# A change to a kernel

A Trainium2 kernel in raw Bass for eight cores. Each change is traced through the code before it is run; then its result is given, and at the end why.

## The inputs

From the reference program:

~~~python
D_MODEL = 1024
BATCH = 32
SEQ = 2048
DEPTH = 2
N_MIXERS = 2
N_MEM = 256
HG_HEADS = 8
HG_DK = D_MODEL // HG_HEADS
HG_DV = D_MODEL // HG_HEADS
D_MIX = HG_HEADS * HG_DV
HG_CHUNK = 16
CONV_WIDTH = 3
XA_HEADS = 4
XA_DH = 128
D_XA = XA_HEADS * XA_DH
D_IN = 4 * D_MIX + D_XA
D_CAT = D_MIX + D_XA
N_HGRN = (DEPTH + 1) // 2
N_CONV = DEPTH // 2
DN_ALPHA = (2 * DEPTH) ** 0.25
DN_BETA = (8 * DEPTH) ** -0.25
LN_EPS = 1e-5
RMS_EPS = 1e-5
kernel_name = "hgrn2_shortconv_memxattn_deepnorm_hybrid"
def setup_inputs(seed: int = 0) -> dict:
    key = jax.random.key(seed)
    ks = jax.random.split(key, 14)
    f32 = jnp.float32
    x = jax.random.normal(ks[0], (BATCH, SEQ, D_MODEL), f32)
    mem = jax.random.normal(ks[1], (BATCH, N_MEM, D_MODEL), f32)
    w_in = jax.random.normal(ks[2], (DEPTH, D_MODEL, D_IN), f32) * D_MODEL ** -0.5
    w_out = jax.random.normal(ks[3], (DEPTH, D_CAT, D_MODEL), f32) * (D_CAT ** -0.5 * DN_BETA)
    ln_g = 1.0 + 0.02 * jax.random.normal(ks[4], (DEPTH, D_MODEL), f32)
    ln_b = 0.02 * jax.random.normal(ks[5], (DEPTH, D_MODEL), f32)
    hgrn_lb_logits = 0.1 * jax.random.normal(ks[6], (N_HGRN + 1, D_MIX), f32)
    hgrn_norm_w = 1.0 + 0.02 * jax.random.normal(ks[7], (N_HGRN, HG_DV), f32)
    conv_w = jax.random.normal(ks[8], (N_CONV, CONV_WIDTH, D_MIX), f32) * CONV_WIDTH ** -0.5
    mem_ln_g = 1.0 + 0.02 * jax.random.normal(ks[9], (D_MODEL,), f32)
    mem_ln_b = 0.02 * jax.random.normal(ks[10], (D_MODEL,), f32)
    w_mem_kv = jax.random.normal(ks[11], (D_MODEL, 2 * D_XA), f32) * D_MODEL ** -0.5
    return {"x": x, "mem": mem, "w_in": w_in, "w_out": w_out, "ln_g": ln_g, "ln_b": ln_b,
            "hgrn_lb_logits": hgrn_lb_logits, "hgrn_norm_w": hgrn_norm_w, "conv_w": conv_w,
            "mem_ln_g": mem_ln_g, "mem_ln_b": mem_ln_b, "w_mem_kv": w_mem_kv}
~~~

## The kernel

This version passes the check below. Parts that the changes do not touch are left out, as marked.

~~~python
import numpy as np
from contextlib import ExitStack
import concourse.bass as bass
import concourse.mybir as mybir
from concourse.bass_utils import run_bass_kernel_spmd
F32 = mybir.dt.float32
BF16 = mybir.dt.bfloat16
AF = mybir.ActivationFunctionType
ALU = mybir.AluOpType
D = 1024
DIN = 4608
NMEM = 256
ST = 512
# ... lines 14 to 17 left out
NCORES = 8
RING = "ABCD"
BANKS = RING + "EFGH"
NPARTS = 9
NRES = 3
CAT_SLOTS = {"h": 12, "x0": 5, "c": 11, "x1": 5}
# ... lines 24 to 27 left out
    def wait_ge(self, sem, value):
        if value > self.met.get(sem.name, 0):
            self.eng.wait_ge(sem, value)
            self.met[sem.name] = value
class Fills:
# ... lines 33 to 37 left out
    def next(self, bank, name):
        if bank is None:
            bank = RING[self.turn % len(RING)]
            self.turn += 1
        self.bank[name] = bank
        self.number[name] = self.count[bank]
        self.count[bank] += 1
        return bank, self.number[name]
SEMS = (
# ... lines 47 to 53 stand in the diff
       "halo_in", "halo_out", "cv0", "cv1", "cv2", "mgate", "conv",
       "xden", "lnst", "lnag", "lneps", "lnrstd", "lnc", "lnout", "xbb"]
)
class Kernel:
    def __init__(self, nc, es, nseq, slen):
        self.nc, self.nseq, self.slen = nc, nseq, slen
        self.nsub = slen // ST
        self.nsb = nseq * self.nsub
        self.nunits = 8 * self.nsb
        self.nsteps = self.nunits + 18
        self.sem = {n: es.enter_context(nc.semaphore(n)) for n in SEMS}
        self.fills = Fills()
        self.part_no = {}
# ... lines 67 to 82 stand in the diff
                self.tile_of_step[s] = len(self.tile_no)
                self.tile_no[self.out_tile(s)] = len(self.tile_no)
# ... lines 85 to 97 stand in the diff
            self.stage_turn.append(turns[t])
            last[t] = f
        self.stage_last = last
        self.loads_of, self.backs_of = {}, {}
# ... lines 102 to 115 stand in the diff
                loads, layer = loads + (l != layer), l
                self.wo_loads[l, sb] = loads
    def has_unit(self, u):
        return 0 <= u < self.nunits
    def memory_read(self, s):
        it, j = divmod(s, 8)
        l, sb, h = (1, it - 2, j) if j < 4 else (0, it, j - 4)
        return (l, sb, h) if 0 <= sb < self.nsb else None
    def out_tile(self, s):
        it, j = divmod(s, 8)
        l, sb, tt = (1, it - 3, j + 2) if j < 2 else (0, it - 1, j - 2) if j < 6 else (1, it - 2, j - 6)
# ... lines 127 to 163 stand in the diff
        return self.sem[f"part{self.part_no[part] % NPARTS}"], 16 * self.loads_of[part]
    def written_back(self, part):
        return self.sem[f"back{self.part_no[part] % NPARTS}"], 16 * self.backs_of[part]
    def full(self, *name):
        f = self.fills
        return self.sem["full_" + f.bank[name]], f.number[name] + 1
# ... lines 170 to 182 left out
def io_tensors(k):
    nc, nt = k.nc, k.nseq * k.slen
    k.x_d = nc.dram_tensor("x", [nt, D], F32, kind="ExternalInput").ap()
    k.xt_d = nc.dram_tensor("xt", [8, 128, nt], F32, kind="ExternalInput").ap()
    k.mem_d = nc.dram_tensor("mem", [k.nseq * NMEM, D], F32, kind="ExternalInput").ap()
# ... lines 188 to 194 left out
    k.mg_d = nc.dram_tensor("mem_ln_g", [1, D], F32, kind="ExternalInput").ap()
    k.mb_d = nc.dram_tensor("mem_ln_b", [1, D], F32, kind="ExternalInput").ap()
# ... lines 197 to 199 left out
    k.woutB = nc.dram_tensor("woutB", [2, 12, 128, D], BF16, kind="Internal").ap()
    k.wkvB = nc.dram_tensor("wkvB", [8, 128, D], BF16, kind="Internal").ap()
    k.x1_d = nc.dram_tensor("x1", [nt, D], F32, kind="Internal").ap()
def weight_rows(part):
    if part[0] == "o":
        return part
    if part[0] in ("k", "w"):
        return "kv", 0, part[2] + (4 if part[0] == "w" else 0)
    l, u, a = part
    return "in", l, 32 + u % 8 if a == 4 else 4 * (u % 8) + a
def weights_f32(k, part):
    kind, l, row = weight_rows(part)
    return k.wout_d[l, row, :, :] if kind == "o" else k.wkv_d[row, :, :] if kind == "kv" else k.win_d[l, row, :, :]
def weights_bf16(k, part):
    kind, l, row = weight_rows(part)
    return k.woutB[l, row, :, :] if kind == "o" else k.wkvB[row, :, :] if kind == "kv" else k.winB[l, row, :, :]
def tiles(k, es):
# ... lines 217 to 220 left out
    k.lng = [k.sb(es, f"lng{l}", [128, D], F32) for l in range(2)]
    k.lnb = [k.sb(es, f"lnb{l}", [128, D], F32) for l in range(2)]
# ... lines 223 to 230 left out
    k.mlg = k.sb(es, "mlg", [128, D], F32)
    k.mlb = k.sb(es, "mlb", [128, D], F32)
    k.mt = k.sb(es, "mt", [128, D], F32)
    k.mtb = k.sb(es, "mtb", [128, D], BF16)
# ... lines 235 to 237 left out
    k.wp = [k.sb(es, f"wp{i}", [128, 8, 128], BF16) for i in range(NPARTS)]
    k.xTa = [k.sb(es, f"xTa{i}", [128, 8, ST], BF16) for i in range(2)]
# ... lines 240 to 243 left out
    k.halo = k.sb(es, "halo", [128, 8, 2], F32)
    k.lnst = [k.sb(es, f"lnst{i}", [128, 2, 6], F32) for i in range(2)]
    k.lnmv = [k.sb(es, f"lnmv{i}", [128, 6], F32) for i in range(2)]
    k.wo = k.sb(es, "wo", [128, 2, 12, ST], BF16)
    k.xTb = k.sb(es, "xTb", [128, 8, ST], BF16)
# ... lines 249 to 255 stand in the diff
    k.Dt = k.sb(es, "Dt", [128, ST], F32)
    k.En = k.sb(es, "En", [128, ST], F32)
    k.rs = k.sb(es, "rs", [128, ST], F32)
    k.gf = [k.sb(es, f"gf{i}", [128, ST], F32) for i in range(2)]
    k.vb = [k.sb(es, f"vb{i}", [128, ST], BF16) for i in range(2)]
# ... lines 261 to 276 left out
def projection(part):
    if part[0] in ("k", "w"):
        return part
    l, u, a = part
    if a == 4:
        return ("xq", l, u // 8, u % 8)
    return (("zq", "zf", "v", "zg"), ("za", "zb", "zc", "zs"))[l][a], u
def tensor_program(k, pe):
    T, S, F = k.nc.tensor, k.sem, k.fills
# ... lines 286 to 288 left out
        return k.bank[b], S["full_" + b]
    def weights(part):
        pe.wait_ge(*k.ready(part))
        return k.wp[k.part_no[part] % NPARTS]
    def project(part, xT):
# ... lines 294 to 299 stand in the diff
        p, full = open_bank(None, *projection(part))
        wp = weights(part)
        for c in range(4):
            cs = slice(c * 128, (c + 1) * 128)
            for kc in range(8):
                mm = T.matmul(p[:, cs], lhsT=xT[:, kc, cs], rhs=wp[:, kc, :], start=(kc == 0), stop=(kc == 7))
        mm.then_inc(full, 1)
    def memory_transposes(sq, mc):
        p, full = open_bank("E", "mt", sq, mc)
        pe.wait_ge(S["ident"], 1)
        pe.wait_ge(S["mtb"], 2 * sq + mc + 1)
        pb = p[:].bitcast(BF16).rearrange("p (k t) -> p k t", k=8)
        for kc in range(8):
            mm = T.transpose(out=pb[:, kc, :], in_=k.mtb[:, kc * 128:(kc + 1) * 128], identity=k.ident[:])
        mm.then_inc(full, 1)
    def memory_keys(part):
        p, full = open_bank(None, *part)
        wp = weights(part)
        pe.wait_ge(*k.drained("mt", part[1], 1))
        for kc in range(8):
            mm = T.matmul(p[:, 0:256], lhsT=wp[:, kc, :], rhs=k.memT[:, kc, :], start=(kc == 0), stop=(kc == 7))
        mm.then_inc(full, 1)
    def memory_values(part):
        p, full = open_bank(None, *part)
        wp = weights(part)
        pe.wait_ge(*k.drained("mt", part[1], 1))
        for mc in range(2):
            cs = slice(mc * 128, (mc + 1) * 128)
            for kc in range(8):
                mm = T.matmul(p[:, cs], lhsT=k.memT[:, kc, cs], rhs=wp[:, kc, :], start=(kc == 0), stop=(kc == 7))
        mm.then_inc(full, 1)
    def unit_scores(u):
        p, full = open_bank("E", "kt", u)
        pe.wait_ge(S["ktb"], u + 1)
        pb = p[:].bitcast(BF16)
        for c in range(4):
            cs = slice(c * 128, (c + 1) * 128)
            mm = T.transpose(out=pb[:, cs], in_=k.ktb[:, cs], identity=k.ident[:])
        mm.then_inc(full, 1)
        p, full = open_bank("F", "sc", u)
        pe.wait_ge(S["qtb"], u + 1)
        for c in range(4):
            cs = slice(c * 128, (c + 1) * 128)
            mm = T.matmul(p[:, cs], lhsT=k.ktb[:, cs], rhs=k.qtb[u % 2][:, cs], start=True, stop=True)
        mm.then_inc(full, 1)
    def unit_state(u):
        p, full = open_bank("G", "ds", u)
        pe.wait_ge(*k.drained("kt", u))
        pe.wait_ge(*k.drained("v", u))
        for c in range(4):
            cs = slice(c * 128, (c + 1) * 128)
            mm = T.matmul(p[:, cs], lhsT=k.ktok[:, cs], rhs=k.vb[u % 2][:, cs], start=True, stop=True)
        mm.then_inc(full, 1)
    def unit_out(u):
        p, full = open_bank("H", "o", u)
        pe.wait_ge(*k.drained("sc", u))
        pe.wait_ge(S["ub"], 4 * u + 4)
        for c in range(4):
            cs = slice(c * 128, (c + 1) * 128)
# ... lines 359 to 363 left out
        p, full = open_bank("G", "ss", u)
        pe.wait_ge(S["sq"], u + 1)
        T.matmul(p[:], lhsT=k.ones[:], rhs=k.sqb[:], start=True, stop=True).then_inc(full, 1)
    def read_scores(l, sb, h):
        pe.wait_ge(*k.drained("xq", l, sb, h))
        pe.wait_ge(*k.drained("k", sb // k.nsub, h))
        for mc, b in enumerate("FG"):
            p, full = open_bank(b, "xs", l, sb, h, mc)
            T.matmul(p[:], lhsT=k.KT[sb // k.nsub % 2][:, h, mc * 128:(mc + 1) * 128], rhs=k.qx[:], start=True, stop=True).then_inc(full, 1)
    def read_values(l, sb, h):
        E = (k.E0, k.E1)
        p, full = open_bank("E", "xv", l, sb, h)
        pe.wait_ge(*k.drained("w", sb // k.nsub, h))
        for mc in range(2):
            pe.wait_ge(*k.drained("xs", l, sb, h, mc))
            mm = T.matmul(p[:], lhsT=k.VV[sb // k.nsub % 2][:, mc, h * 128:(h + 1) * 128], rhs=E[mc][:], start=(mc == 0), stop=(mc == 1))
        mm.then_inc(full, 1)
        p, full = open_bank("F", "xd", l, sb, h)
        for mc in range(2):
            mm = T.matmul(p[:], lhsT=k.ones[:], rhs=E[mc][:], start=(mc == 0), stop=(mc == 1))
        mm.then_inc(full, 1)
    def out_half(l, sb, tt, half):
# ... lines 386 to 393 stand in the diff
        mm.then_inc(full, 1)
    def transposes(sb, tt):
        p, full = open_bank("E", "yt", sb, tt)
        pe.wait_ge(S["xbb"], 4 * sb + tt + 1)
        pb = p[:].bitcast(BF16).rearrange("p (k t) -> p k t", k=8)
        for kc in range(8):
            mm = T.transpose(out=pb[:, kc, :], in_=k.xbb[tt][:, kc * 128:(kc + 1) * 128], identity=k.ident[:])
        mm.then_inc(full, 1)
    for s in range(k.nsteps):
        it, j = divmod(s, 8)
        u, v = s, s - 14
        unit, ends, conv = k.has_unit(u), k.has_unit(u - 1), k.has_unit(v)
# ... lines 406 to 413 stand in the diff
            project((0, u, 1), xT)
        if fresh:
            transposes(it - 1, 1)
        if unit:
            project((0, u, 0), xT)
        if ends:
            unit_scores(u - 1)
        if unit:
            project((0, u, 3), xT)
        if fresh:
            transposes(it - 1, 2)
        if ends:
            unit_state(u - 1)
        if unit:
            project_rows((0, u, 2), xT)
        if fresh:
# ... lines 430 to 443 stand in the diff
        if tile:
            out_half(*tile, 0)
        if read:
            read_scores(*read)
        if tile:
# ... lines 449 to 455 left out
        if read:
            read_values(*read)
        if ends:
            unit_square_sums(u - 1)
        if conv:
# ... lines 461 to 466 stand in the diff
    A.activation(out=k.lbp[:, 0, :], in_=k.lbl[:, 1, :], func=AF.Sigmoid).then_inc(S["lbsig"], 1)
    def memory_norm(sq, mc):
        act.wait_ge(S["mneg"], 2 * sq + mc + 1)
        A.activation(out=k.mt[:], in_=k.mt[:], func=AF.Identity, scale=k.mmv[:, 2:3], bias=k.mmv[:, 3:4]).then_inc(S["mnorm"], 1)
    def memory_columns(sq, mc):
        if sq >= 1:
            act.wait_ge(*k.full("w", sq - 1, 3))
        act.wait_ge(*k.full("mt", sq, mc))
        pb = k.psum("mt", sq, mc)[:].bitcast(BF16).rearrange("p (k t) -> p k t", k=8)
        A.copy(out=k.memT[:, :, mc * 128:(mc + 1) * 128], in_=pb).then_inc(k.drain("mt", sq, mc), 1)
    def memory_keys(part):
        kind, sq, h = part
        if sq >= 2:
            act.wait_ge(*k.full("xs", 1, k.nsub * (sq - 1) - 1, h, 1))
        act.wait_ge(*k.full(*part))
        A.copy(out=k.KT[sq % 2][:, h, :], in_=k.psum(*part)[:, 0:256]).then_inc(k.drain(*part), 1)
    def memory_values(part):
        kind, sq, h = part
        if sq >= 2:
            act.wait_ge(*k.full("xv", 1, k.nsub * (sq - 1) - 1, h))
        act.wait_ge(*k.full(*part))
        A.copy(out=k.VV[sq % 2][:, :, h * 128:(h + 1) * 128], in_=k.psum(*part)[:, 0:256].rearrange("p (m f) -> p m f", m=2)).then_inc(k.drain(*part), 1)
# ... lines 489 to 556 left out
    def row_cast(l, sb, tt):
        if sb >= 1:
            act.wait_ge(*k.full("yt", sb - 1, tt))
        n = k.tile_no[l, sb, tt]
        act.wait_ge(S["lnout"], n + 1)
        A.copy(out=k.xbb[tt][:], in_=k.xres[n % NRES][:]).then_inc(S["xbb"], 1)
# ... lines 563 to 574 left out
        A.activation(out=k.sg[:], in_=k.psum("zs", v)[:], func=AF.Silu).then_inc(k.drain("zs", v), 1)
    def conv_tap2(v):
        c = v % 8
        act.wait_ge(S["convw"], 16)
        act.wait_ge(S["conv"], v)
# ... lines 580 to 594 stand in the diff
            unit_gate(u)
            unit_log(u)
# ... lines 597 to 617 stand in the diff
            conv_a(v)
        if read:
            read_den(*read)
        if k.has_unit(u - 1):
            unit_rms(u - 1)
        if k.has_unit(v):
# ... lines 624 to 626 left out
def vector_program(k, dve):
    V, S = k.nc.vector, k.sem
# ... lines 629 to 631 left out
    def memory_stats(sq, mc):
        n = 2 * sq + mc
        dve.wait_ge(S["mem_in"], 16 * (n + 1))
        dve.wait_ge(S["mnorm"], n)
        for hf in range(2):
            V.bn_stats(out=k.mstat[:, hf, :], in_=k.mt[:, hf * 512:(hf + 1) * 512]).then_inc(S["mstat"], 1)
        dve.wait_ge(S["mstat"], 2 * n + 2)
        V.bn_aggr(out=k.mmv[:, 0:2], in_=k.mstat[:].rearrange("p a b -> p (a b)")).then_inc(S["mvar"], 1)
        dve.wait_ge(S["mvar"], 2 * n + 1)
        V.tensor_scalar(out=k.mmv[:, 1:2], in0=k.mmv[:, 1:2], scalar1=LN_EPS, scalar2=None, op0=ALU.add).then_inc(S["mvar"], 1)
    def memory_shift(sq, mc):
        n = 2 * sq + mc
        dve.wait_ge(S["mrstd"], n + 1)
        V.scalar_tensor_tensor(out=k.mmv[:, 3:4], in0=k.mmv[:, 0:1], scalar=-1.0, in1=k.mmv[:, 2:3], op0=ALU.mult, op1=ALU.mult).then_inc(S["mneg"], 1)
    def memory_affine(sq, mc):
        n = 2 * sq + mc
        dve.wait_ge(S["mnorm"], n + 1)
        dve.wait_ge(S["affine"], 32)
        V.tensor_tensor(out=k.mt[:], in0=k.mt[:], in1=k.mlg[:], op=ALU.mult).then_inc(S["mscale"], 1)
        dve.wait_ge(S["mscale"], n + 1)
        if n >= 1:
            dve.wait_ge(*k.full("mt", (n - 1) // 2, (n - 1) % 2))
        V.tensor_tensor(out=k.mtb[:], in0=k.mt[:], in1=k.mlb[:], op=ALU.add).then_inc(S["mtb"], 1)
    memory_stats(0, 0)
    dve.wait_ge(S["lbsig"], 1)
    V.tensor_scalar(out=k.lbp[:, 0, :], in0=k.lbp[:, 0, :], scalar1=-0.5, scalar2=0.5, op0=ALU.mult, op1=ALU.add).then_inc(S["lbp"], 1)
    dve.wait_ge(S["lbp"], 1)
    V.tensor_scalar(out=k.lbp[:, 1, :], in0=k.lbp[:, 0, :], scalar1=-1.0, scalar2=1.0, op0=ALU.mult, op1=ALU.add).then_inc(S["lbp"], 1)
# ... lines 660 to 668 stand in the diff
        return u // 8 % k.nsub == 0
    def closes(u):
        return u // 8 % k.nsub == k.nsub - 1
    def feature_major(sb, tt):
        if sb >= 1:
# ... lines 674 to 688 left out
    def unit_state(u):
        dg, W, ds = k.dg[u % 2], k.W[u % 8], k.psum("ds", u)
        dve.wait_ge(S["dgx"], u + 1)
        for c in range(4):
            cs = slice(c * 128, (c + 1) * 128)
            if c > 0:
                dve.wait_ge(S["state"], 3 * u + c)
            elif u >= 8:
# ... lines 697 to 702 left out
            else:
                V.scalar_tensor_tensor(out=W[:], in0=W[:], scalar=dg[:, 4 + c:5 + c], in1=ds[:, cs], op0=ALU.mult, op1=ALU.add).then_inc(S["state"] if c < 3 else k.drain("ds", u), 1)
    def unit_scan(u):
# ... lines 706 to 709 left out
        V.tensor_tensor_scan(out=k.lf[:], data0=onesb, data1=k.lf[:], initial=0.0 if begins(u) else k.bcar[:, h:h + 1], op0=ALU.mult, op1=ALU.add).then_inc(S["scan"], 1)
# ... lines 711 to 724 left out
    def unit_keys(u):
# ... lines 726 to 729 left out
        V.scalar_tensor_tensor(out=k.ktb[:], in0=k.thf[:], scalar=-1.0, in1=k.En[:], op0=ALU.add, op1=ALU.mult).then_inc(S["ktb"], 1)
# ... lines 731 to 735 left out
    def unit_out(u):
# ... lines 737 to 741 left out
        old = u - CAT_SLOTS["h"]
        if old >= 0:
            dve.wait_ge(*k.full("y", 0, old // 8, 3, 1))
        dve.wait_ge(S["sq"], u + 1)
        V.scalar_tensor_tensor(out=k.cat("h", u), in0=k.psum("o", u)[:], scalar=k.normw[:, 0:1], in1=k.rs[:], op0=ALU.mult, op1=ALU.mult).then_inc(k.drain("o", u), 1)
    def read_out(l, sb, h):
# ... lines 748 to 750 left out
        old = n - CAT_SLOTS[kind]
        if old >= 0:
            dve.wait_ge(*k.full("y", l, old // 4, 3, 1))
        V.tensor_tensor(out=k.cat(kind, n), in0=k.psum("xv", l, sb, h)[:], in1=k.rden[:], op=ALU.mult).then_inc(k.drain("xv", l, sb, h), 1)
    def residual(l, sb, tt):
        n = k.tile_no[l, sb, tt]
        xr, st, mv = k.xres[n % NRES], k.lnst[n % 2], k.lnmv[n % 2]
        dve.wait_ge(S[f"x_res{n % NRES}"], 16 * (n // NRES + 1))
        for half in range(2):
            name, hs = ("y", l, sb, tt, half), slice(half * 512, (half + 1) * 512)
            dve.wait_ge(*k.full(*name))
            V.scalar_tensor_tensor(out=xr[:, hs], in0=xr[:, hs], scalar=ALPHA, in1=k.psum(*name)[:], op0=ALU.mult, op1=ALU.add).then_inc(k.drain(*name), 1)
            dve.wait_ge(*k.drained(*name))
            V.bn_stats(out=st[:, half, :], in_=xr[:, hs]).then_inc(S["lnst"], 1)
# ... lines 765 to 767 left out
        V.tensor_scalar(out=mv[:, 1:2], in0=mv[:, 1:2], scalar1=LN_EPS, scalar2=None, op0=ALU.add).then_inc(S["lneps"], 1)
    def normalise(l, sb, tt):
        n = k.tile_no[l, sb, tt]
        xr, mv = k.xres[n % NRES], k.lnmv[n % 2]
        dve.wait_ge(S[f"lng{l}"], 32)
        V.scalar_tensor_tensor(out=xr[:], in0=xr[:], scalar=mv[:, 0:1], in1=k.lng[l][:], op0=ALU.subtract, op1=ALU.mult).then_inc(S["lnc"], 1)
        dve.wait_ge(S["lnc"], n + 1)
        dve.wait_ge(S["lnrstd"], n + 1)
        V.scalar_tensor_tensor(out=xr[:], in0=xr[:], scalar=mv[:, 2:3], in1=k.lnb[l][:], op0=ALU.mult, op1=ALU.add).then_inc(S["lnout"], 1)
# ... lines 777 to 783 left out
    def conv_taps(v):
# ... lines 785 to 787 left out
        V.scalar_tensor_tensor(out=k.cv[:], in0=k.ub[:, 1:ST + 1], scalar=k.convw[:, 1, c:c + 1], in1=k.cv[:], op0=ALU.mult, op1=ALU.add).then_inc(S["cv1"], 1)
        dve.wait_ge(S["cv1"], v + 1)
        V.scalar_tensor_tensor(out=k.cv[:], in0=k.ub[:, 0:ST], scalar=k.convw[:, 0, c:c + 1], in1=k.cv[:], op0=ALU.mult, op1=ALU.add).then_inc(S["cv2"], 1)
    def conv_out(v):
        dve.wait_ge(S["cv2"], v + 1)
        dve.wait_ge(S["mgate"], v + 1)
        old = v - CAT_SLOTS["c"]
        if old >= 0:
            dve.wait_ge(*k.full("y", 1, old // 8, 3, 1))
        V.tensor_tensor(out=k.cat("c", v), in0=k.sg[:], in1=k.cv[:], op=ALU.mult).then_inc(S["conv"], 1)
    for s in range(k.nsteps):
        it, j = divmod(s, 8)
        u, v = s, s - 14
        read, tile = k.memory_read(s), k.out_tile(s)
# ... lines 802 to 809 stand in the diff
        if fresh:
            feature_major(it - 1, 1)
        if k.has_unit(u - 1):
            unit_scores(u - 1)
        if fresh:
            feature_major(it - 1, 2)
        if k.has_unit(u - 1):
            unit_state(u - 1)
        if fresh:
# ... lines 819 to 826 stand in the diff
        if read:
            read_out(*read)
        if k.has_unit(u - 1):
            unit_out(u - 1)
        if k.memory_rows(s):
            memory_stats(*k.memory_rows(s))
        if k.has_unit(v):
            conv_product(v)
def pool_program(k, pool):
    P, S = k.nc.gpsimd, k.sem
    def load_x(sb):
        if sb >= 2:
            pool.wait_ge(*k.full("v", 8 * (sb - 2) + 7))
            pool.wait_ge(*k.full("xq", 0, sb - 2, 3))
        P.dma_start(out=k.xTa[sb % 2][:], in_=k.xt_d[:, :, sb * ST:(sb + 1) * ST].rearrange("k p t -> p k t")).then_inc(S[f"x_in{sb % 2}"], 16)
    def rstd(tile):
        n = k.tile_no[tile]
        mv = k.lnmv[n % 2]
        pool.wait_ge(S["lneps"], n + 1)
        P.tensor_tensor(out=mv[:, 2:3], in0=mv[:, 1:2], in1=k.mhalf[:], op=ALU.pow).then_inc(S["lnrstd"], 1)
    def halo_in(v):
        pool.wait_ge(S["cv2"], v)
        if v // 8 % k.nsub == 0:
            P.memset(k.ub[:, 0:2], 0.0).then_inc(S["halo_in"], 1)
        else:
            pool.wait_ge(S["halo_out"], v - 7)
            P.tensor_copy(k.ub[:, 0:2], k.halo[:, v % 8, :]).then_inc(S["halo_in"], 1)
    def halo_out(v):
        pool.wait_ge(*k.drained("zc", v))
        pool.wait_ge(S["halo_in"], v + 1)
        P.tensor_copy(k.halo[:, v % 8, :], k.ub[:, ST:ST + 2]).then_inc(S["halo_out"], 1)
    def gate(v):
        pool.wait_ge(*k.drained("za", v))
# ... lines 860 to 888 stand in the diff
    P.memset(k.ones[:], 1.0).then_inc(S["consts"], 1)
    for h in range(8):
        P.memset(k.W[h][:], 0.0)
    P.memset(k.rho[:], 0.0).then_inc(S["fresh"], 1)
    for part in first[2:]:
        cast(part)
    P.memset(k.rmseps[:], RMS_EPS).then_inc(S["zero"], 1)
    P.memset(k.tmpf[:], 1.0).then_inc(S["zero"], 1)
    pool.wait_ge(S["zero"], 2)
    P.affine_select(out=k.cmask[:], in_=k.tmpf[:], pattern=[[1, 128]], compare_op=ALU.is_ge, fill=0.0, base=0, channel_multiplier=-1)
# ... lines 899 to 922 stand in the diff
            memory_rstd(*k.memory_rows(s))
        if k.has_unit(v):
# ... lines 925 to 968 stand in the diff
        n = k.tile_no[l, sb, tt]
        rows = slice(sb * ST + tt * 128, sb * ST + (tt + 1) * 128)
        if n >= NRES:
            sp.wait_ge(S[f"stored{n % NRES}"], 16 * (n // NRES))
            if k.tiles[n - NRES][0] == 0:
                pl, psb, ptt = k.tiles[n - NRES]
                sp.wait_ge(S["xbb"], 4 * psb + ptt + 1)
        else:
            sp.wait_ge(S["recast"], k.stage_last[2 + n] + 1)
        if l == 1:
            m = k.tile_no[0, sb, tt]
            sp.wait_ge(S[f"stored{m % NRES}"], 16 * (m // NRES + 1))
        Y.dma_start(out=k.xres[n % NRES][:], in_=(k.x1_d if l else k.x_d)[rows, :]).then_inc(S[f"x_res{n % NRES}"], 16)
    def store_rows(l, sb, tt):
        n = k.tile_no[l, sb, tt]
        rows = slice(sb * ST + tt * 128, sb * ST + (tt + 1) * 128)
        sp.wait_ge(S["lnout"], n + 1)
        Y.dma_start(out=(k.y_d if l else k.x1_d)[rows, :], in_=k.xres[n % NRES][:]).then_inc(S[f"stored{n % NRES}"], 16)
# ... lines 987 to 1021 stand in the diff
        if tile:
            load_rows(*tile)
# ... lines 1024 to 1032 stand in the diff
    nc = bass.Bass("TRN2", target_bir_lowering=False)
    with ExitStack() as es:
        k = Kernel(nc, es, nseq, slen)
        pe, act, dve, pool, sp = (Queue(e) for e in (nc.tensor, nc.scalar, nc.vector, nc.gpsimd, nc.sync))
        io_tensors(k)
        tiles(k, es)
# ... lines 1039 to 1042 left out
        sync_program(k, sp)
# ... lines 1044 to 1057 left out
def kernel(**inputs):
    x = np.ascontiguousarray(np.asarray(inputs["x"], dtype=np.float32))
    mem = np.ascontiguousarray(np.asarray(inputs["mem"], dtype=np.float32))
    Bt, S, _ = x.shape
    nseq = Bt // NCORES
    key = (nseq, S)
    if key not in _NC_CACHE:
        _NC_CACHE[key] = build(nseq, S)
# ... lines 1066 to 1079 left out
    for c in range(NCORES):
        m = dict(shared)
        m["x"] = x[c * nseq:(c + 1) * nseq].reshape(nseq * S, D)
        m["xt"] = np.ascontiguousarray(m["x"].T).reshape(8, 128, nseq * S)
        m["mem"] = mem[c * nseq:(c + 1) * nseq].reshape(nseq * NMEM, D)
        in_maps.append(m)
    res = run_bass_kernel_spmd(nc, in_maps, core_ids=list(range(NCORES)))
    out = np.concatenate([r["y"].reshape(nseq, S, D) for r in res.results], axis=0)
    return out.astype(np.float32)
~~~

## The check

Each version is built for the chip and then run in the instruction-level simulator with its race detector on. The run must end, and the outputs must be finite and agree with the reference within bounds. A version can fail by a data race, a semaphore race, a deadlock, NaN or inf, wrong values, a read of memory that it has not written, or a refusal by the build. The simulator fills memory that was never written with NaN and refuses most reads of bytes that still belong to an earlier tile. The race detector takes semaphore waits and drains, with what follows from them, as order. Queue order serves between TensorE's matmuls and transposes, except in the row-tile case below; on another engine it does not order a compute instruction's write after an earlier compute instruction's read, whatever the distance. It also counts as data races, when nothing orders them, two engines on one PSUM bank and 32-partition quadrant, reads included; two matmuls from different row tiles of one tiling mode into one bank and quadrant; and two Pool instructions in which different Q7 cores both read or both write the same 16 partitions, the cores being counted from each operand's start partition. A wait on an engine's compute instruction covers its earlier compute instructions. Most reads of SBUF or PSUM bytes last written under another tensor's name are refused, padding included.

## Change 1, to the kernel above

~~~diff
--- before.py
+++ after.py
@@ -47,7 +47,7 @@
     ["full_" + b for b in BANKS] + ["drained_" + b for b in BANKS]
     + ["consts", "mhalf", "ident", "fresh", "zero", "params", "affine", "lng0", "lng1", "lbl", "lbp", "convw", "normw", "lbsig"]
     + ["mem_in", "mstat", "mvar", "mrstd", "mneg", "mnorm", "mscale", "mtb"]
-    + [f"stage{i}" for i in range(5)] + ["recast"]
+    + [f"stage{i}" for i in range(8)] + ["recast", "bounce", "wo_back0", "wo_back1"] + [f"x_first{c}" for c in range(4)]
     + [f"{n}{i}" for n in ("part", "back") for i in range(NPARTS)] + [f"wo_load{i}" for i in range(4)]
     + [f"{n}{i}" for n in ("x_res", "stored") for i in range(NRES)] + ["x_in0", "x_in1"]
     + ["lf", "en", "ed", "dgx", "rs", "rsg", "sq", "scan", "rho", "dsub", "carry", "dgd", "rho0", "ktb", "qtb", "ub", "state",
@@ -67,16 +67,9 @@
         self.read_no = {}
         self.tile_no = {}
         self.tile_of_step = {}
-        self.casts = {s: [] for s in range(self.nsteps)}
-        self.first_use = []
-        seen = set()
         for s in range(self.nsteps):
             for part in self.parts(s):
                 self.part_no[part] = len(self.part_no)
-                if weight_rows(part) not in seen:
-                    seen.add(weight_rows(part))
-                    self.casts[s].append(part)
-                    self.first_use.append(part)
             if self.memory_read(s):
                 self.read_no[self.memory_read(s)] = len(self.read_no)
             if self.out_tile(s):
@@ -85,13 +78,20 @@
         self.tiles = list(self.tile_no)
         self.reads = list(self.read_no)
         self.part_list = list(self.part_no)
-        self.cast_no = {part: f for f, part in enumerate(self.first_use)}
-        self.home = {weight_rows(part): part for part in self.first_use}
+        self.cast_list = []
+        early = 0
+        for s in range(self.nsteps):
+            self.cast_list += self.unit_casts(s)
+            if s < 8:
+                self.cast_list += self.other_casts(s)
+                early = len(self.cast_list)
+            else:
+                self.cast_list += self.other_casts(s)
+        self.cast_no = {part: f for f, part in enumerate(self.cast_list)}
         self.stage_of, self.stage_turn, self.stage_before = [], [], []
         last, turns = {}, {}
-        early = sum(len(self.casts[s]) for s in range(8))
-        for f in range(len(self.first_use)):
-            t = f % 5 if f < early else f % 2
+        for f in range(len(self.cast_list)):
+            t = (0, 1, 2, 3, 4)[f % 5] if f < early else (0, 1, 5, 6, 7)[f % 5]
             self.stage_of.append(t)
             self.stage_before.append(last.get(t))
             turns[t] = turns.get(t, 0) + 1
@@ -102,14 +102,14 @@
         loads, backs = [0] * NPARTS, [0] * NPARTS
         for part, n in self.part_no.items():
             r = n % NPARTS
-            if part in self.cast_no:
+            if part not in self.cast_no:
+                loads[r] += 1
+                self.loads_of[part] = loads[r]
+            elif self.goes_back(part):
                 backs[r] += 1
                 self.backs_of[part] = backs[r]
-            else:
-                loads[r] += 1
-                self.loads_of[part] = loads[r]
         self.wo_loads, self.wo_fresh = {}, {}
-        loads, layer = 0, None
+        loads, layer = 0, 0
         for l, sb, tt in self.tiles:
             if tt == 0:
                 self.wo_fresh[l, sb] = l != layer
@@ -127,37 +127,55 @@
         return (l, sb, tt) if 0 <= sb < self.nsb else None
     def memory_parts(self, s):
         it, j = divmod(s, 8)
-        if it == 0 and 1 <= j <= 4:
-            return [("k", 0, j - 1), ("w", 0, j - 1)]
+        if it == 0 and 2 <= j <= 5:
+            return [("k", 0, j - 2), ("w", 0, j - 2)]
         sq = (it + 1) // self.nsub
-        if it >= 1 and (it + 1) % self.nsub == 0 and sq < self.nseq:
-            return [("k", sq, j) if j < 4 else ("w", sq, j - 4)]
+        if it >= 1 and (it + 1) % self.nsub == 0 and sq < self.nseq and j >= 4:
+            return [("k", sq, j - 4), ("w", sq, j - 4)]
         return []
     def memory_rows(self, s, after=0):
-        it, j = divmod(s - after, 8)
-        sq = (it + 2) // self.nsub
-        if it >= 0 and (it + 2) % self.nsub == 0 and 1 <= sq < self.nseq and j in (0, 3):
-            return (sq, j // 3)
+        s -= after
+        if s == 0:
+            return (0, 1)
+        for half, at in enumerate((s - 6, s - 9)):
+            it = at // 8
+            if at % 8 == 0 and it >= 0 and (it + 2) % self.nsub == 0 and 1 <= (it + 2) // self.nsub < self.nseq:
+                return ((it + 2) // self.nsub, half)
         return None
     def out_pieces(self, s):
-        if s in (2, 3):
-            return [("o", 0, s - 2)]
-        if 4 <= s < 9:
+        if 1 <= s < 5:
+            return [("o", 0, s - 1)]
+        if 5 <= s < 9:
             return [("o", 0, 2 * s - 6), ("o", 0, 2 * s - 5)]
         if 10 <= s < 22:
             return [("o", 1, s - 10)]
         return []
-    def parts(self, s):
+    def unit_parts(self, s):
+        return [(0, s, a) for a in (1, 0, 3, 2)] if self.has_unit(s) else []
+    def other_parts(self, s):
         out = []
-        if self.has_unit(s):
-            out += [(0, s, a) for a in (1, 0, 3, 2)]
-        out += self.memory_parts(s)
         if self.memory_read(s):
             l, sb, h = self.memory_read(s)
             out += [(l, 8 * sb + h, 4)]
         if self.has_unit(s - 14):
             out += [(1, s - 14, a) for a in (0, 1, 2, 3)]
-        return out + self.out_pieces(s)
+        return out + self.memory_parts(s)
+    def parts(self, s):
+        return self.unit_parts(s) + self.other_parts(s)
+    def is_cast(self, part):
+        if part[0] in ("k", "w"):
+            return part[1] == 0
+        return part[1] < (8 if part[0] else 16)
+    def goes_back(self, part):
+        return self.is_cast(part) and (part[0] != 0 or part[1] >= 8)
+    def home(self, part):
+        if part[0] in ("k", "w"):
+            return (part[0], 0, part[2])
+        return part[0], part[1] % 8 + (0 if part[0] else 8), part[2]
+    def unit_casts(self, s):
+        return [part for part in self.unit_parts(s) if self.is_cast(part)]
+    def other_casts(self, s):
+        return self.out_pieces(s) + [part for part in self.other_parts(s) if self.is_cast(part)]
     def ready(self, part):
         if part in self.cast_no:
             return self.sem["recast"], self.cast_no[part] + 1
@@ -249,7 +267,7 @@
     k.xbb = [k.sb(es, f"xbb{i}", [128, D], BF16) for i in range(4)]
     k.xres = [k.sb(es, f"xres{i}", [128, D], F32) for i in range(NRES)]
     k.cats = {n: k.sb(es, "cat_" + n, [128, c, ST], BF16) for n, c in CAT_SLOTS.items()}
-    k.stage = [k.lng[1], k.lnb[1]] + k.xres
+    k.stage = [k.lng[1], k.lnb[1]] + k.xres + [k.mlg, k.mlb, k.mt]
     k.thf = k.sb(es, "thf", [128, ST], F32)
     k.qf = k.sb(es, "qf", [128, ST], F32)
     k.lf = k.sb(es, "lf", [128, ST], F32)
@@ -294,6 +312,8 @@
         p, full = open_bank(None, *projection(part))
         wp = weights(part)
         for kc in range(8):
+            if part == (0, 0, 1) and kc % 2 == 0:
+                pe.wait_ge(S[f"x_first{kc // 2}"], 16)
             mm = T.matmul(p[:], lhsT=wp[:, kc, :], rhs=xT[:, kc, :], start=(kc == 0), stop=(kc == 7))
         mm.then_inc(full, 1)
     def project_rows(part, xT):
@@ -386,8 +406,11 @@
         p, full = open_bank(None, "y", l, sb, tt, half)
         pe.wait_ge(S["conv" if l else "drained_H"], 8 * sb + 8)
         pe.wait_ge(*k.drained("xv", l, sb, 3))
-        for g in range(2):
-            pe.wait_ge(S[f"wo_load{half * 2 + g}"], 16 * k.wo_loads[l, sb])
+        if k.wo_loads[l, sb] == 0:
+            pe.wait_ge(S["recast"], k.cast_no["o", 0, 6 * half + 5] + 1)
+        else:
+            for g in range(2):
+                pe.wait_ge(S[f"wo_load{half * 2 + g}"], 16 * k.wo_loads[l, sb])
         for kc in range(12):
             rows = k.cat("hc"[l], 8 * sb + kc) if kc < 8 else k.cat(("x0", "x1")[l], 4 * sb + kc - 8)
             mm = T.matmul(p[:], lhsT=rows[:, tt * 128:(tt + 1) * 128], rhs=k.wo[:, half, kc, :], start=(kc == 0), stop=(kc == 11))
@@ -406,8 +429,8 @@
         fresh = j == 6 and 0 <= it - 1 < k.nsb
         read, tile = k.memory_read(s), k.out_tile(s)
         xT = k.xTa[it % 2]
-        if unit:
-            pe.wait_ge(S[f"x_in{it % 2}"], 16 * (it // 2 + 1))
+        if unit and it > 0:
+            pe.wait_ge(S[f"x_in{it % 2}"], 16 * ((it + 1) // 2))
         if fresh:
             transposes(it - 1, 0)
         if unit:
@@ -430,14 +453,9 @@
             transposes(it - 1, 3)
         if s == 0:
             memory_transposes(0, 0)
-            memory_transposes(0, 1)
-        if k.memory_rows(s, 2):
-            memory_transposes(*k.memory_rows(s, 2))
-        for part in k.memory_parts(s):
-            if part[0] == "k":
-                memory_keys(part)
-            else:
-                memory_values(part)
+        rows = k.memory_rows(s, 2 if s < 8 else 3)
+        if rows:
+            memory_transposes(*rows)
         if read:
             l, sb, h = read
             project((l, 8 * sb + h, 4), k.xTb if l else xT)
@@ -461,6 +479,11 @@
             project((1, v, 1), k.xTb)
             project((1, v, 2), k.xTb)
             project((1, v, 3), k.xTb)
+        for part in k.memory_parts(s):
+            if part[0] == "k":
+                memory_keys(part)
+            else:
+                memory_values(part)
 def scalar_program(k, act):
     A, S = k.nc.scalar, k.sem
     act.wait_ge(S["lbl"], 16 + 1)
@@ -580,15 +603,17 @@
         act.wait_ge(*k.drained("zc", v))
         A.activation(out=k.cv[:], in_=k.ub[:, 2:ST + 2], func=AF.Copy, scale=k.convw[:, 2, c:c + 1]).then_inc(S["cv0"], 1)
     memory_norm(0, 0)
-    memory_norm(0, 1)
     for s in range(k.nsteps):
         u, v = s, s - 14
         unit, read, tile = k.has_unit(u), k.memory_read(s), k.out_tile(s)
         if k.has_unit(v - 1):
             conv_tap2(v - 1)
             conv_gate(v - 1)
-        if k.memory_rows(s, 1):
-            memory_norm(*k.memory_rows(s, 1))
+        for part in k.memory_parts(s - 1):
+            if part[0] == "k":
+                memory_keys(part)
+            else:
+                memory_values(part)
         if unit:
             unit_forget(u)
             unit_query(u)
@@ -597,21 +622,17 @@
             unit_value(u)
         if s == 0:
             memory_columns(0, 0)
-        for part in k.memory_parts(s):
-            if part[0] == "k":
-                memory_keys(part)
-            else:
-                memory_values(part)
         if read:
             read_query(*read)
         if unit:
             unit_decay(u)
-        if s == 0:
-            memory_columns(0, 1)
+        if k.memory_rows(s, 1):
+            memory_norm(*k.memory_rows(s, 1))
         if read:
             read_exp(*read)
-        if k.memory_rows(s, 2):
-            memory_columns(*k.memory_rows(s, 2))
+        rows = k.memory_rows(s, 2 if s < 8 else 3)
+        if rows:
+            memory_columns(*rows)
         if k.has_unit(u - 1):
             unit_squares(u - 1)
         if k.has_unit(v):
@@ -660,9 +681,6 @@
     V.tensor_scalar(out=k.lbp[:, 2, :], in0=k.lbp[:, 0, :], scalar1=-1.0, scalar2=None, op0=ALU.mult).then_inc(S["lbp"], 1)
     memory_shift(0, 0)
     memory_affine(0, 0)
-    memory_stats(0, 1)
-    memory_shift(0, 1)
-    memory_affine(0, 1)
     dve.wait_ge(S["consts"], 1)
     dve.wait_ge(S["fresh"], 1)
     def begins(u):
@@ -802,8 +820,6 @@
         fresh = j == 6 and 0 <= it - 1 < k.nsb
         if fresh:
             feature_major(it - 1, 0)
-        if k.memory_rows(s, 1):
-            memory_shift(*k.memory_rows(s, 1))
         if k.has_unit(v - 1):
             conv_taps(v - 1)
             conv_out(v - 1)
@@ -819,8 +835,12 @@
             feature_major(it - 1, 3)
         if k.has_unit(u):
             unit_scan(u)
+        if k.memory_rows(s, 1):
+            memory_shift(*k.memory_rows(s, 1))
         if k.has_unit(u):
             unit_keys(u)
+        if s == 1:
+            memory_affine(0, 1)
         if tile:
             residual(*tile)
             normalise(*tile)
@@ -860,29 +880,41 @@
         pool.wait_ge(*k.drained("zs", v))
         P.tensor_tensor(out=k.sg[:], in0=k.zaf[:], in1=k.sg[:], op=ALU.mult).then_inc(S["mgate"], 1)
     def cast(part):
-        f, n = k.cast_no[part], k.part_no[part]
-        if n >= NPARTS:
-            old = k.part_list[n - NPARTS]
-            if old[0] != "o":
+        f = k.cast_no[part]
+        pool.wait_ge(S[f"stage{k.stage_of[f]}"], 16 * k.stage_turn[f])
+        if part[:2] == ("o", 0):
+            half, g = divmod(part[2], 6)
+            out = k.wo[:, half, 2 * g:2 * g + 2, :].rearrange("p k f -> p (k f)")
+        elif part[:2] == ("o", 1):
+            out = k.mtb[:]
+            pool.wait_ge(*k.full("mt", 0, 1))
+            pool.wait_ge(S["bounce"], 16 * part[2])
+        else:
+            n = k.part_no[part]
+            out = k.wp[n % NPARTS][:].rearrange("p k j -> p (k j)")
+            if n >= NPARTS:
+                old = k.part_list[n - NPARTS]
                 pool.wait_ge(*k.full(*projection(old)))
-            if old in k.cast_no:
-                pool.wait_ge(*k.written_back(old))
-        pool.wait_ge(S[f"stage{k.stage_of[f]}"], 16 * k.stage_turn[f])
-        P.tensor_copy(k.wp[n % NPARTS][:].rearrange("p k j -> p (k j)"), k.stage[k.stage_of[f]][:]).then_inc(S["recast"], 1)
+                if k.goes_back(old):
+                    pool.wait_ge(*k.written_back(old))
+        P.tensor_copy(out, k.stage[k.stage_of[f]][:]).then_inc(S["recast"], 1)
     def memory_rstd(sq, mc):
         pool.wait_ge(S["mvar"], 2 * (2 * sq + mc) + 2)
         P.tensor_tensor(out=k.mmv[:, 2:3], in0=k.mmv[:, 1:2], in1=k.mhalf[:], op=ALU.pow).then_inc(S["mrstd"], 1)
     def memory_affine(sq, mc):
         n = 2 * sq + mc
         pool.wait_ge(S["mnorm"], n + 1)
+        pool.wait_ge(S["affine"], 64)
         P.tensor_tensor(out=k.mt[:], in0=k.mt[:], in1=k.mlg[:], op=ALU.mult).then_inc(S["mscale"], 1)
         pool.wait_ge(S["mscale"], n + 1)
         pool.wait_ge(*k.full("mt", (n - 1) // 2, (n - 1) % 2))
+        pool.wait_ge(S["bounce"], 16 * 12)
         P.tensor_tensor(out=k.mtb[:], in0=k.mt[:], in1=k.mlb[:], op=ALU.add).then_inc(S["mtb"], 1)
-    load_x(0)
+    for c in range(4):
+        P.dma_start(out=k.xTa[0][:, 2 * c:2 * c + 2, :], in_=k.xt_d[2 * c:2 * c + 2, :, 0:ST].rearrange("k p t -> p k t")).then_inc(S[f"x_first{c}"], 16)
     P.memset(k.mhalf[:], -0.5).then_inc(S["mhalf"], 1)
     pool.wait_ge(S["mhalf"], 1)
-    first = k.casts[0]
+    first = k.unit_casts(0)
     for part in first[:2]:
         cast(part)
     memory_rstd(0, 0)
@@ -899,24 +931,21 @@
     P.affine_select(out=k.tmpf[:], in_=k.tmpf[:], pattern=[[-1, 128]], compare_op=ALU.is_equal, fill=0.0, base=0, channel_multiplier=1).then_inc(S["zero"], 1)
     pool.wait_ge(S["zero"], 3)
     P.tensor_copy(k.ident[:], k.tmpf[:]).then_inc(S["ident"], 1)
-    memory_rstd(0, 1)
     for s in range(k.nsteps):
         it, j = divmod(s, 8)
         v = s - 14
         if k.has_unit(v - 1):
             gate(v - 1)
+        if s >= 8 and k.memory_rows(s, 2):
+            memory_affine(*k.memory_rows(s, 2))
         if k.has_unit(v):
             halo_in(v)
-        if s > 8:
-            for part in k.casts[s]:
-                cast(part)
-        if k.memory_rows(s, 2):
-            memory_affine(*k.memory_rows(s, 2))
+        for part in k.other_casts(s):
+            cast(part)
         if j == 4 and it + 1 < k.nsb:
             load_x(it + 1)
-        if s < 8:
-            for part in k.casts[s + 1]:
-                cast(part)
+        for part in k.unit_casts(s + 1):
+            cast(part)
         if k.out_tile(s):
             rstd(k.out_tile(s))
         if k.memory_rows(s):
@@ -925,44 +954,45 @@
             halo_out(v)
 def sync_program(k, sp):
     Y, S = k.nc.sync, k.sem
-    state = {"stored": 0}
-    def store_parts(upto):
-        while state["stored"] <= upto:
-            part = k.first_use[state["stored"]]
-            sp.wait_ge(S["recast"], state["stored"] + 1)
-            n = k.part_no[part]
-            Y.dma_start(out=weights_bf16(k, part), in_=k.wp[n % NPARTS][:].rearrange("p k j -> p (k j)")).then_inc(S[f"back{n % NPARTS}"], 16)
-            state["stored"] += 1
+    done = {"casts": 0}
+    def stage(part):
+        f = k.cast_no[part]
+        t = k.stage_of[f]
+        if k.stage_before[f] is not None:
+            write_back(k.stage_before[f])
+            sp.wait_ge(S["recast"], k.stage_before[f] + 1)
+        if t >= 5:
+            sp.wait_ge(S["mtb"], 2)
+        Y.dma_start(out=k.stage[t][:], in_=weights_f32(k, part)).then_inc(S[f"stage{t}"], 16)
+    def write_back(upto):
+        for f in range(done["casts"], upto):
+            part = k.cast_list[f]
+            if part[:2] == ("o", 1):
+                sp.wait_ge(S["recast"], f + 1)
+                Y.dma_start(out=weights_bf16(k, part), in_=k.mtb[:]).then_inc(S["bounce"], 16)
+            elif part[0] != "o" and k.goes_back(part):
+                sp.wait_ge(S["recast"], f + 1)
+                n = k.part_no[part]
+                Y.dma_start(out=weights_bf16(k, part), in_=k.wp[n % NPARTS][:].rearrange("p k j -> p (k j)")).then_inc(S[f"back{n % NPARTS}"], 16)
+        done["casts"] = max(upto, done["casts"])
     def load_part(part):
         n = k.part_no[part]
-        if n >= NPARTS and k.part_list[n - NPARTS] in k.cast_no:
-            store_parts(k.cast_no[k.part_list[n - NPARTS]])
-        if part in k.cast_no:
-            f = k.cast_no[part]
-            if k.stage_before[f] is not None:
-                sp.wait_ge(S["recast"], k.stage_before[f] + 1)
-            Y.dma_start(out=k.stage[k.stage_of[f]][:], in_=weights_f32(k, part)).then_inc(S[f"stage{k.stage_of[f]}"], 16)
-            if f >= 3 and k.stage_before[f] is not None:
-                store_parts(k.stage_before[f])
-            return
-        home = k.home[weight_rows(part)]
-        store_parts(k.cast_no[home])
-        sp.wait_ge(*k.written_back(home))
+        sp.wait_ge(*k.written_back(k.home(part)))
         old = k.part_list[n - NPARTS]
-        if old[0] != "o":
-            sp.wait_ge(*k.full(*projection(old)))
-        if old in k.cast_no:
+        sp.wait_ge(*k.full(*projection(old)))
+        if k.goes_back(old):
             sp.wait_ge(*k.written_back(old))
         Y.dma_start(out=k.wp[n % NPARTS][:].rearrange("p k j -> p (k j)"), in_=weights_bf16(k, part)).then_inc(S[f"part{n % NPARTS}"], 16)
+    def write_back_out():
+        for half in range(2):
+            rows = slice(6 * half, 6 * half + 6)
+            sp.wait_ge(S["recast"], k.cast_no["o", 0, 6 * half + 5] + 1)
+            Y.dma_start(out=k.woutB[0, rows, :, :].rearrange("q p f -> p q f"), in_=k.wo[:, half, :, :].rearrange("p (q k) f -> p q (k f)", q=6)).then_inc(S[f"wo_back{half}"], 16)
     def load_out(l, sb, half):
-        first = k.tile_no[l, sb, 0]
-        if first > 0:
-            sp.wait_ge(*k.full("y", *k.tiles[first - 1], half))
+        sp.wait_ge(*k.full("y", *k.tiles[k.tile_no[l, sb, 0] - 1], half))
+        sp.wait_ge(S[f"wo_back{half}"], 16)
+        sp.wait_ge(S["bounce"], 16 * 12)
         for g in range(2):
-            for q in range(3):
-                home = ("o", l, 6 * half + 3 * g + q)
-                store_parts(k.cast_no[home])
-                sp.wait_ge(*k.written_back(home))
             rows = slice(6 * half + 3 * g, 6 * half + 3 * g + 3)
             Y.dma_start(out=k.wo[:, half, 6 * g:6 * g + 6, :].rearrange("p (q k) f -> p q (k f)", q=3), in_=k.woutB[l, rows, :, :].rearrange("q p f -> p q f")).then_inc(S[f"wo_load{half * 2 + g}"], 16)
     def load_rows(l, sb, tt):
@@ -987,35 +1017,45 @@
     def load_memory(sq, mc):
         n = 2 * sq + mc
         sp.wait_ge(S["mtb"], n)
+        if sq > 0:
+            sp.wait_ge(S["recast"], k.stage_last[7] + 1)
         Y.dma_start(out=k.mt[:], in_=k.mem_d[n * 128:(n + 1) * 128, :]).then_inc(S["mem_in"], 16)
     def load_norm(l):
         Y.dma_start(out=k.lng[l][:], in_=k.lng_d[l:l + 1, :].partition_broadcast(128)).then_inc(S[f"lng{l}"], 16)
         Y.dma_start(out=k.lnb[l][:], in_=k.lnb_d[l:l + 1, :].partition_broadcast(128)).then_inc(S[f"lng{l}"], 16)
-    load_memory(0, 0)
+    def load_affine():
+        Y.dma_start(out=k.mlg[:], in_=k.mg_d[0:1, :].partition_broadcast(128)).then_inc(S["affine"], 16)
+        Y.dma_start(out=k.mlb[:], in_=k.mb_d[0:1, :].partition_broadcast(128)).then_inc(S["affine"], 16)
+    stage((0, 0, 1))
     Y.dma_start(out=k.lbl[:], in_=k.lbl_d[:, :, :]).then_inc(S["lbl"], 16)
     with k.nc.allow_non_contiguous_dma(reason="one column"):
         Y.dma_start(out=k.normw[:], in_=k.nw_d[:, :]).then_inc(S["normw"], 16)
-    for part in k.parts(0)[:4]:
-        load_part(part)
-    Y.dma_start(out=k.mlg[:], in_=k.mg_d[0:1, :].partition_broadcast(128)).then_inc(S["affine"], 16)
-    Y.dma_start(out=k.mlb[:], in_=k.mb_d[0:1, :].partition_broadcast(128)).then_inc(S["affine"], 16)
-    load_memory(0, 1)
+    load_memory(0, 0)
+    for part in k.unit_casts(0)[1:]:
+        stage(part)
+    load_affine()
     for s in range(k.nsteps + 2):
-        parts = k.parts(s)
         tile = k.out_tile(s)
         reload = tile and tile[2] == 0 and k.wo_fresh[tile[0], tile[1]]
-        for part in parts[:4]:
-            if s > 0:
+        for part in k.unit_parts(s):
+            if not k.is_cast(part):
                 load_part(part)
+            elif s > 0:
+                stage(part)
         if k.out_tile(s - 2):
             store_rows(*k.out_tile(s - 2))
+        for part in k.other_casts(s):
+            stage(part)
+        if k.other_casts(s - 1) or k.unit_casts(s):
+            write_back(k.cast_no[(k.unit_casts(s) or k.other_casts(s - 1))[-1]] + 1)
         if k.memory_rows(s):
             load_memory(*k.memory_rows(s))
-        for part in parts[4:8]:
+        loads = [part for part in k.other_parts(s) if not k.is_cast(part)]
+        for part in loads[:-1]:
             load_part(part)
         if reload:
             load_out(tile[0], tile[1], 0)
-        for part in parts[8:]:
+        for part in loads[-1:]:
             load_part(part)
         if reload:
             load_out(tile[0], tile[1], 1)
@@ -1024,9 +1064,12 @@
         if s == 4:
             load_norm(0)
             Y.dma_start(out=k.convw[:], in_=k.cw_d[:, :, :]).then_inc(S["convw"], 16)
-        if s == 21:
-            sp.wait_ge(S["recast"], len(k.first_use))
+        if s == 12:
+            write_back_out()
+        if s == 22:
+            sp.wait_ge(S["recast"], len(k.cast_list))
             load_norm(1)
+            load_affine()
     for r in range(NRES):
         sp.wait_ge(S[f"stored{r}"], 16 * len(range(r, len(k.tiles), NRES)))
 def build(nseq, slen):
~~~

### Trace

1. Hunks in order.
 - SEMS: `stage0..7`, `bounce`, `wo_back0/1`, `x_first0..3`.
 - Kernel: `cast_list` replaces `first_use`; five stages early, then `(0, 1, 5, 6, 7)[f % 5]`; `backs_of` only for `goes_back`; `wo_loads` starts at 0; new schedules for memory parts, memory rows and out pieces.
 - tiles: `mlg, mlb, mt` join `k.stage`.
 - PE: `x_first` waits, `recast` wait in `out_half`, `x_in` count, memory work moved to the end of a step.
 - ACT and DVE: memory steps moved.
 - Pool: `cast` into `wp`, `wo` or `mtb`; `x` loaded in four DMAs.
 - SP: `stage`, `write_back`, `write_back_out`, `load_affine`.

2. Do cast numbers match Pool's order? `cast_list` is unit(0), other(0), unit(1), other(1), and so on. Pool does `first = k.unit_casts(0)`, then per step `other_casts(s)` and `unit_casts(s + 1)`. The sequences are identical, so `recast >= f + 1` names cast f. SP stages in that order too.

3. Stage reuse. Residues 0 and 1 keep stages 0 and 1; residues 2, 3, 4 change from 2, 3, 4 to 5, 6, 7 after step 7. Every reuse has `stage_before = f - 5` and waits for `recast`. Stages 5 to 7 first wait `mtb >= 2`: DVE's second affine has then read `mt, mlg, mlb`, having itself waited `affine` 32 and `mnorm`. `xres` loads wait `stage_last[2 + n] + 1`.

4. Steps 14 and 15, the densest: can SP wait on a cast that needs a write-back SP has not issued? Step 14 has 4 unit casts and 6 others (o1 piece 4, xq, four conv); each step has 9 parts, so the old slot owner sits one step earlier. The last conv stage of step 14 waits for the o1 piece cast five earlier. That cast needs `bounce` 16*4, that is piece 3's write-back, and `write_back(k.stage_before[f])` has just issued everything below. Unit 15's stages wait for step 14's xq and conv casts, whose old parts are in step 13; the step-14 call `write_back(...unit_casts(s)...)` covers unit 14 and so other(13). No cycle.

5. Step 16, the first non-cast unit: `load_part((0,16,1))` waits `written_back` of home (0,8,1) and of old (0,15,1). Step 15's write-back reaches `unit_casts(15)[-1] + 1`, so both were issued. At step 20 units and xq are loads; xq's old part is step 19's read, covered by `other_casts(19)`. At step 22 conv loads have old (1,7,a), covered by `other_casts(21)` before the loads.

6. Units 0..7 are not written back. `home` gives `u % 8 + 8` for layer 0, whose rows agree (`4 * (u % 8) + a`, `32 + u % 8`). Parts k and w use sequence 0. Every waited `backs_of` exists.

7. `wo`. Piece (0, 6*half+g) lands in `wo[:, half, 2g:2g+2, :]`, the layout that `load_out` uses. Pieces 10 and 11 are cast in step 8; tile (0,0,0) is step 10, and `out_half` waits for piece 5 or 11. `write_back_out` at 12 waits on the same casts. Layer 1's first load (step 22) waits the last y, `wo_back` and `bounce` 192. Piece 11 of layer 1 is cast in step 21 and written back in step 22 before `load_out`. `wo_loads[1,0] = 1` matches.

8. `mtb` as bounce. The first o1 cast waits `full("mt",0,1)`, so PE has finished reading it; each later one waits `bounce` 16*q; Pool's affine waits 192. The completion count of 16 means the DMA has landed, as the Trainium skill's DMA page states, and one bounce is in flight at a time.

9. Memory, sequence 0. SP loads (0,1) after `mtb >= 1`; stats at DVE step 0, rstd at Pool step 0, shift, norm and affine at step 1, transposes and columns at step 2, keys from step 2. On ACT the norm follows `unit_decay(1)`, and DVE's shift follows `unit_scan(1)`, so decay is not starved. Sequence 1: load at 22 and 25, norm 23 and 26, Pool affine 24 and 27, transposes 25 and 28, keys 28..31. The load at 25 waits `mtb >= 3`, made in step 24. Pool's `affine` 64 comes from step 22 after all casts.

10. Do the moved drains jam the ring? In step 4 the fills are zf, zq, zg, v, xq, k, w. In step 5, zf and zq reuse v's and xq's banks, zg and v reuse k's and w's. ACT drains k and w at the start of step 5, before `unit_forget`. At 28 the last fills are conv's four, k, w; ACT's step 29 runs the conv gate, then k and w. No loop. Bank E: `mt` precedes `read_values`; ACT's columns follow `read_exp`, which needs only F and G. No loop there either.

11. `x_in`: block 1 uses `x_in1` 16, block 2 `x_in0` 16, block 4 `x_in0` 32; `(it + 1) // 2` gives 1, 1, 2. Block 0's four DMAs each have a semaphore, and (0,0,1) waits all four before later projections on the same queue.

12. Slots for loads with 11 parts (step 28): w's old part is zq of the same step, which PE reaches before any work that needs later SP instructions. At step 30 `load_out` half 0 sits before w's load and needs only y(0,2,3). The last w load needs zq(30), ahead of `out_half`. This closes.

13. Step -1 and the two steps past the end give empty lists. Apart from `affine`, `lng0` and `lng1`, whose waits take the totals, DMA semaphores with several increments are serial per slot: a `wp` write waits for the previous write-back. Operands are 128 by 1024 copies on Pool in SBUF, no PSUM. No tile grows; eleven semaphores are net new; the printed names stay below the 256 on the core, of which some are reserved.

14. No fault was found. The riskiest new access is the reuse of `mt`, `mlg`, `mlb` and `mtb` as staging, closed by `sp.wait_ge(S["mtb"], 2)`, `pool.wait_ge(*k.full("mt", 0, 1))` and the `bounce` waits. The next risk is an SP to Pool cycle, closed by `write_back(k.stage_before[f])`. The forecast is that the version passes.

Verdict before the run: it passes the check (chance of passing: 80 in 100).

### Result

The version passed the check. It also gave the right result on a Trainium2 chip.

## Why change 1 passed

A near version deadlocked:

~~~text
DeadlockException: Deadlock detected!
simulate(): machine quiescent with 5 timeline(s) still parked — deadlock:
  Core 0: SP waits for PL, PL waits for SP.
  Core 0: SP is stuck at I-42737 (EventSemaphore, just before kernel.py:965): recast (Sem146) is 90 and must be >= 91. PL I-40859 (TensorCopy, kernel.py:900) would add 1, but comes 1 instruction after I-40858, where PL is stuck; 49 more instructions would add to it.
  Core 0: PL is stuck at I-40858 (EventSemaphore, just before kernel.py:900): bounce (Sem147) is 48 and must be >= 64. SP I-42739 (DMACopy, kernel.py:971) would add 16, but comes 2 instructions after I-42737, where SP is stuck; 8 more instructions would add to it.
[cut]
~~~

From that version to this one:

~~~diff
--- before.py
+++ after.py
@@ -960,4 +960,5 @@
         t = k.stage_of[f]
         if k.stage_before[f] is not None:
+            write_back(k.stage_before[f])
             sp.wait_ge(S["recast"], k.stage_before[f] + 1)
         if t >= 5:
~~~

The tightest place is step 14, where SP and Pool each hold what the other needs. The casts run 54 through step 7, 60, 64, 69, 74, 80, 86, so (o,1,4) is cast 90. Its cast waits `S["bounce"], 16 * part[2]`, which is 64: piece 3 must have been written out of `mtb`. Piece 3 is cast 84. The step-13 call reaches only `unit_casts(13)[-1] + 1`, which is 84 and excludes it. The next per-step call comes after all of `other_casts(14)` has been staged.

The last of those, cast 95, has `stage_before` 90 and waits `recast` >= 91. In the near version SP therefore waits for a cast that waits for a store SP issues later. The message shows this: SP at `recast` 90 needing 91, Pool at `bounce` 48 needing 64, and the missing DMACopy two instructions after SP's wait.

The line `write_back(k.stage_before[f])` closes it. Staging cast 90 calls `write_back(85)`, which issues piece 3's store before SP reaches the wait on cast 90. The rule comes from the code: an in-order issuing queue must not wait on a consumer that needs a store issued later. The message confirms it.

The trace in hindsight. The forecast was right, and step 4 decided it: it asked about this cycle and named the closing line. Two side claims are false. Step 4, "each step has 9 parts, so the old slot owner sits one step earlier": steps 12 and 13 have 5, step 28 has 11, and the old owners of unit 14's parts are in step 12. The owners it then uses, step 13 for step 14's xq and conv parts, are correct. Step 13, "eleven semaphores are net new": three stages, `bounce`, two `wo_back` and four `x_first` make ten. The other counts tested agree with the code. The pass settles the remaining cycle doubts of steps 5, 10 and 12.

To carry over. When a change defers stores on a queue that also issues loads, find for each wait on that queue the consumer it waits for, and check that every store this consumer needs is issued before that wait, counting exclusive range ends exactly.
